# Input-projection start: the two-half load, split and product sequence extended from the first weight chunk to the first two

A Trainium2 kernel in raw Bass, reviewed for correctness before it was run.

## The reference

~~~python
import jax, jax.numpy as jnp
from jax import lax
import numpy as np
D_MODEL = 2048
BATCH = 1
SEQ = 256
DEPTH = 1
EPS = 1e-6
Q_BLOCK = 128
NEG = -1e30
MLA_HEADS = 8
MLA_Q_RANK = 512
MLA_KV_RANK = 256
MLA_NOPE = 128
MLA_ROPE = 64
MLA_V = 128
ROPE_THETA = 10000.0
NSA_HEADS = 16
NSA_KV_GROUPS = 2
NSA_HPG = NSA_HEADS // NSA_KV_GROUPS
NSA_DK = 64
NSA_DV = 64
CMP_LEN = 32
CMP_STRIDE = 16
CMP_HIDDEN = 256
SEL_LEN = 64
SEL_TOPK = 16
WINDOW = 512
FORCE_BONUS = 1e4
NSA_KV_WIDTH = NSA_KV_GROUPS * (NSA_DK + NSA_DV)
MIX_WIDTH = MLA_HEADS * MLA_V + NSA_HEADS * NSA_DV
MLP_HIDDEN = 4 * D_MODEL
IN_SIZES = (MLA_Q_RANK, MLA_KV_RANK, MLA_ROPE, NSA_HEADS * NSA_DK,
            NSA_KV_WIDTH, NSA_KV_WIDTH, NSA_KV_WIDTH, 3 * NSA_HEADS)
IN_WIDTH = sum(IN_SIZES)
kernel_name = "hybrid_mla_nsa_block"
def rmsnorm(x, w):
    xf = x.astype(jnp.float32)
    y = xf * lax.rsqrt(jnp.mean(xf * xf, axis=-1, keepdims=True) + EPS)
    return (y * w.astype(jnp.float32)).astype(x.dtype)
def _split_cols(t, sizes):
    offs = np.cumsum(sizes)[:-1].tolist()
    return jnp.split(t, offs, axis=-1)
def rope_cos_sin(positions, dim):
    inv = 1.0 / (ROPE_THETA ** (jnp.arange(0, dim, 2, dtype=jnp.float32) / dim))
    ang = positions.astype(jnp.float32)[..., None] * inv
    return jnp.cos(ang), jnp.sin(ang)
def apply_rope(x, cos, sin):
    xf = x.astype(jnp.float32)
    half = xf.shape[-1] // 2
    x1, x2 = xf[..., :half], xf[..., half:]
    return jnp.concatenate([x1 * cos - x2 * sin, x2 * cos + x1 * sin], axis=-1).astype(x.dtype)
def alibi_slopes(n):
    start = 2.0 ** (-8.0 / n)
    return start ** jnp.arange(1, n + 1, dtype=jnp.float32)
def masked_softmax(s, mask):
    p = jax.nn.softmax(jnp.where(mask, s, NEG), axis=-1)
    return jnp.where(mask, p, 0.0)
def mla_attention(c_q, c_kv, k_rope, positions, q_norm_w, w_uq, kv_norm_w, w_ukv):
    B, T, _ = c_q.shape
    q = (rmsnorm(c_q, q_norm_w) @ w_uq).reshape(B, T, MLA_HEADS, MLA_NOPE + MLA_ROPE)
    q_nope, q_pe = q[..., :MLA_NOPE], q[..., MLA_NOPE:]
    kv = (rmsnorm(c_kv, kv_norm_w) @ w_ukv).reshape(B, T, MLA_HEADS, MLA_NOPE + MLA_V)
    k_nope, v = kv[..., :MLA_NOPE], kv[..., MLA_NOPE:]
    cos, sin = rope_cos_sin(positions, MLA_ROPE)
    q_pe = apply_rope(q_pe, cos[:, :, None], sin[:, :, None])
    k_pe = apply_rope(k_rope, cos, sin)
    scale = (MLA_NOPE + MLA_ROPE) ** -0.5
    nb = T // Q_BLOCK
    qn_b = jnp.moveaxis(q_nope.reshape(B, nb, Q_BLOCK, MLA_HEADS, MLA_NOPE), 1, 0)
    qp_b = jnp.moveaxis(q_pe.reshape(B, nb, Q_BLOCK, MLA_HEADS, MLA_ROPE), 1, 0)
    kpos = jnp.arange(T)
    def block(args):
        i, qn, qp = args
        s = (jnp.einsum('bqhd,bkhd->bhqk', qn, k_nope)
             + jnp.einsum('bqhd,bkd->bhqk', qp, k_pe)).astype(jnp.float32) * scale
        qpos = i * Q_BLOCK + jnp.arange(Q_BLOCK)
        p = masked_softmax(s, kpos[None, :] <= qpos[:, None])
        return jnp.einsum('bhqk,bkhd->bqhd', p.astype(v.dtype), v)
    out = lax.map(block, (jnp.arange(nb), qn_b, qp_b))
    return jnp.moveaxis(out, 0, 1).reshape(B, T, MLA_HEADS * MLA_V)
def nsa_attention(q, kv_cmp, kv_slc, kv_win, gate_logits,
                  cmp_pos_k, cmp_pos_v, cmp_w1_k, cmp_w2_k, cmp_w1_v, cmp_w2_v):
    B, T, _ = q.shape
    G, HG = NSA_KV_GROUPS, NSA_HPG
    q = q.reshape(B, T, G, HG, NSA_DK)
    gates = jax.nn.sigmoid(gate_logits.astype(jnp.float32)).reshape(B, T, G, HG, 3).astype(q.dtype)
    def kv_split(kv):
        kv = kv.reshape(B, T, G, NSA_DK + NSA_DV)
        return kv[..., :NSA_DK], kv[..., NSA_DK:]
    k_c, v_c = kv_split(kv_cmp)
    k_s, v_s = kv_split(kv_slc)
    k_w, v_w = kv_split(kv_win)
    n_cmp = (T - CMP_LEN) // CMP_STRIDE + 1
    cmp_start = jnp.arange(n_cmp) * CMP_STRIDE
    cmp_end = cmp_start + CMP_LEN - 1
    tok_idx = cmp_start[:, None] + jnp.arange(CMP_LEN)[None, :]
    def compress(t, pos, w1, w2):
        blk = t[:, tok_idx] + pos[None, None, :, None, :]
        blk = blk.transpose(0, 1, 3, 2, 4).reshape(B, n_cmp, G, CMP_LEN * t.shape[-1])
        return jax.nn.gelu(blk @ w1) @ w2
    k_cmp = compress(k_c, cmp_pos_k, cmp_w1_k, cmp_w2_k)
    v_cmp = compress(v_c, cmp_pos_v, cmp_w1_v, cmp_w2_v)
    n_sel = T // SEL_LEN
    top_k = min(SEL_TOPK, n_sel)
    sel_start = jnp.arange(n_sel) * SEL_LEN
    overlap = ((cmp_start[:, None] <= sel_start[None, :] + SEL_LEN - 1)
               & (cmp_end[:, None] >= sel_start[None, :])).astype(jnp.float32)
    slopes = alibi_slopes(NSA_HEADS).reshape(G, HG)[None, :, :, None, None]
    k_s_g = k_s.transpose(0, 2, 1, 3)
    v_s_g = v_s.transpose(0, 2, 1, 3)
    k_w_pad = jnp.pad(k_w, ((0, 0), (WINDOW, 0), (0, 0), (0, 0)))
    v_w_pad = jnp.pad(v_w, ((0, 0), (WINDOW, 0), (0, 0), (0, 0)))
    scale = NSA_DK ** -0.5
    gather = jax.vmap(jax.vmap(lambda src, idx: src[idx]))
    blk_ids = jnp.arange(n_sel)
    nb = T // Q_BLOCK
    q_b = jnp.moveaxis(q.reshape(B, nb, Q_BLOCK, G, HG, NSA_DK), 1, 0)
    g_b = jnp.moveaxis(gates.reshape(B, nb, Q_BLOCK, G, HG, 3), 1, 0)
    def block(args):
        i, qb, gb = args
        qpos = i * Q_BLOCK + jnp.arange(Q_BLOCK)
        s = jnp.einsum('bqghd,bngd->bghqn', qb, k_cmp).astype(jnp.float32) * scale
        dist = qpos[:, None] - cmp_end[None, :]
        s = s - slopes * dist.astype(jnp.float32)
        p_c = masked_softmax(s, dist >= 0)
        o_c = jnp.einsum('bghqn,bngd->bqghd', p_c.astype(v_cmp.dtype), v_cmp)
        imp = jnp.einsum('bghqn,ns->bgqs', p_c, overlap)
        cur = qpos // SEL_LEN
        forced = ((blk_ids[None, :] == 0) | (blk_ids[None, :] == cur[:, None])
                  | (blk_ids[None, :] == cur[:, None] - 1)).astype(jnp.float32)
        score = jnp.where(blk_ids[None, :] <= cur[:, None], imp + FORCE_BONUS * forced, NEG)
        top_val, top_idx = lax.top_k(score, top_k)
        tok = (top_idx[..., None] * SEL_LEN + jnp.arange(SEL_LEN)).reshape(B, G, Q_BLOCK, top_k * SEL_LEN)
        blk_ok = jnp.repeat(top_val > NEG * 0.5, SEL_LEN, axis=-1)
        k_sel = gather(k_s_g, tok)
        v_sel = gather(v_s_g, tok)
        s = jnp.einsum('bqghd,bgqmd->bghqm', qb, k_sel).astype(jnp.float32) * scale
        dist = qpos[None, None, :, None] - tok
        s = s - slopes * dist[:, :, None].astype(jnp.float32)
        p_s = masked_softmax(s, ((dist >= 0) & blk_ok)[:, :, None])
        o_s = jnp.einsum('bghqm,bgqmd->bqghd', p_s.astype(v_sel.dtype), v_sel)
        kw = lax.dynamic_slice_in_dim(k_w_pad, i * Q_BLOCK, WINDOW + Q_BLOCK, axis=1)
        vw = lax.dynamic_slice_in_dim(v_w_pad, i * Q_BLOCK, WINDOW + Q_BLOCK, axis=1)
        kpos = i * Q_BLOCK - WINDOW + jnp.arange(WINDOW + Q_BLOCK)
        dist = qpos[:, None] - kpos[None, :]
        mask = (dist >= 0) & (dist < WINDOW) & (kpos[None, :] >= 0)
        s = jnp.einsum('bqghd,bkgd->bghqk', qb, kw).astype(jnp.float32) * scale
        s = s - slopes * dist.astype(jnp.float32)
        p_w = masked_softmax(s, mask)
        o_w = jnp.einsum('bghqk,bkgd->bqghd', p_w.astype(vw.dtype), vw)
        return gb[..., 0:1] * o_c + gb[..., 1:2] * o_s + gb[..., 2:3] * o_w
    out = lax.map(block, (jnp.arange(nb), q_b, g_b))
    return jnp.moveaxis(out, 0, 1).reshape(B, T, NSA_HEADS * NSA_DV)
def setup_inputs(seed: int = 0) -> dict:
    key = jax.random.key(seed)
    ks = jax.random.split(key, 24)
    f32 = jnp.float32
    def w(k, shape, fan_in):
        return jax.random.normal(k, shape, f32) * (fan_in ** -0.5)
    def gain(k, shape):
        return 1.0 + 0.02 * jax.random.normal(k, shape, f32)
    L = DEPTH
    return {
        "x": jax.random.normal(ks[0], (BATCH, SEQ, D_MODEL), f32),
        "positions": jnp.broadcast_to(jnp.arange(SEQ, dtype=jnp.int32), (BATCH, SEQ)),
        "attn_norm_w": gain(ks[1], (L, D_MODEL)),
        "w_in": w(ks[2], (L, D_MODEL, IN_WIDTH), D_MODEL),
        "mla_q_norm_w": gain(ks[3], (L, MLA_Q_RANK)),
        "mla_w_uq": w(ks[4], (L, MLA_Q_RANK, MLA_HEADS * (MLA_NOPE + MLA_ROPE)), MLA_Q_RANK),
        "mla_kv_norm_w": gain(ks[5], (L, MLA_KV_RANK)),
        "mla_w_ukv": w(ks[6], (L, MLA_KV_RANK, MLA_HEADS * (MLA_NOPE + MLA_V)), MLA_KV_RANK),
        "cmp_pos_k": 0.1 * jax.random.normal(ks[7], (L, CMP_LEN, NSA_DK), f32),
        "cmp_pos_v": 0.1 * jax.random.normal(ks[8], (L, CMP_LEN, NSA_DV), f32),
        "cmp_w1_k": w(ks[9], (L, CMP_LEN * NSA_DK, CMP_HIDDEN), CMP_LEN * NSA_DK),
        "cmp_w2_k": w(ks[10], (L, CMP_HIDDEN, NSA_DK), CMP_HIDDEN),
        "cmp_w1_v": w(ks[11], (L, CMP_LEN * NSA_DV, CMP_HIDDEN), CMP_LEN * NSA_DV),
        "cmp_w2_v": w(ks[12], (L, CMP_HIDDEN, NSA_DV), CMP_HIDDEN),
        "mla_out_norm_w": gain(ks[13], (L, MLA_HEADS * MLA_V)),
        "nsa_out_norm_w": gain(ks[14], (L, NSA_HEADS * NSA_DV)),
        "w_o": w(ks[15], (L, MIX_WIDTH, D_MODEL), MIX_WIDTH),
        "mlp_norm_w": gain(ks[16], (L, D_MODEL)),
        "w_up": w(ks[17], (L, D_MODEL, MLP_HIDDEN), D_MODEL),
        "w_down": w(ks[18], (L, MLP_HIDDEN, D_MODEL), MLP_HIDDEN),
        "final_norm_w": gain(ks[19], (D_MODEL,)),
    }
def reference(x, positions, attn_norm_w, w_in, mla_q_norm_w, mla_w_uq, mla_kv_norm_w, mla_w_ukv,
              cmp_pos_k, cmp_pos_v, cmp_w1_k, cmp_w2_k, cmp_w1_v, cmp_w2_v,
              mla_out_norm_w, nsa_out_norm_w, w_o, mlp_norm_w, w_up, w_down, final_norm_w):
    h = x
    for l in range(DEPTH):
        n = rmsnorm(h, attn_norm_w[l])
        proj = n @ w_in[l]
        c_q, c_kv, k_rope, q_nsa, kv_cmp, kv_slc, kv_win, gate_logits = _split_cols(proj, IN_SIZES)
        y_mla = mla_attention(c_q, c_kv, k_rope, positions, mla_q_norm_w[l], mla_w_uq[l],
                              mla_kv_norm_w[l], mla_w_ukv[l])
        y_nsa = nsa_attention(q_nsa, kv_cmp, kv_slc, kv_win, gate_logits,
                              cmp_pos_k[l], cmp_pos_v[l], cmp_w1_k[l], cmp_w2_k[l],
                              cmp_w1_v[l], cmp_w2_v[l])
        y = jnp.concatenate([rmsnorm(y_mla, mla_out_norm_w[l]),
                             rmsnorm(y_nsa, nsa_out_norm_w[l])], axis=-1)
        h = h + y @ w_o[l]
        n = rmsnorm(h, mlp_norm_w[l])
        h = h + jnp.square(jax.nn.relu(n @ w_up[l])) @ w_down[l]
    return rmsnorm(h, final_norm_w)
_drawn_inputs = setup_inputs
def setup_inputs(seed=0):
    import zlib
    import numpy as np
    out = dict(_drawn_inputs(seed))
    spreads = {}
    factors = {'mla_q_norm_w': 5.986,
     'mla_kv_norm_w': 3.747,
     'cmp_pos_k': 8.0,
     'mla_out_norm_w': 5.162,
     'nsa_out_norm_w': 5.519,
     'mlp_norm_w': 3.818,
     'final_norm_w': 2.929}
    for name, (base, spread) in spreads.items():
        noise = np.random.default_rng([zlib.crc32(name.encode()), seed]).standard_normal(out[name].shape)
        drawn = base * np.exp(spread * noise) if base else spread * noise
        out[name] = __import__('jax').numpy.asarray(drawn.astype(out[name].dtype))
    for name, factor in factors.items():
        out[name] = (out[name] * factor).astype(out[name].dtype)
    return out
~~~

## The kernel before

This version passed the check below.

Parts that the change does not touch are left out, as marked.

~~~python
from contextlib import ExitStack
import numpy as np
import concourse.bass as bass
from concourse import mybir
F32 = mybir.dt.float32
F32R = mybir.dt.float32r
I32 = mybir.dt.int32
ALU = mybir.AluOpType
ACT = mybir.ActivationFunctionType
AX = mybir.AxisListType
P = 128
T, D = 256, 2048
TT = T // P
KT = D // P
EPS = 1e-6
QR, KVR, NOPE, ROPE, MH, MV = 512, 256, 128, 64, 8, 128
NH, NG, DK = 16, 2, 64
CMP_LEN, CMP_STRIDE, CMP_HID = 32, 16, 256
NC = (T - CMP_LEN) // CMP_STRIDE + 1
WINDOW, SEL_LEN, SEL_TOPK = 512, 64, 16
assert T // SEL_LEN <= SEL_TOPK and WINDOW >= T
HID = 4 * D
CW = 832
BW = 816
OFF_Q = CW
OFF_B = CW + NH * DK
MLA_SCALE = float(NOPE + ROPE) ** -0.5
NSA_SCALE = float(DK) ** -0.5
HALF = ROPE // 2
SLOPE = [float(np.float32(2.0 ** (-8.0 / NH)) ** (h + 1)) for h in range(NH)]
BIG = 1e30
SEEN = 3 * P
TWO_PI = 2.0 * np.pi
# ... lines 34 to 36 left out
PI_IN = float(np.nextafter(np.float32(np.pi), np.float32(0)))
MAGIC = float(1.5 * 2 ** 23)
PRM = dict(attn=0, mlp=16, c=32, y=38, posk=54, posv=70)
NPRM = 86
C_IN, B_IN, UQ_PE, UQ_NOPE, UKV_K, UKV_V, WO_M, WO_N, MLP0 = 0, 8, 16, 17, 19, 20, 33, 41, 49
CMP = (21, 23, 25, 27)
A_IN = (22, 24, 26, 28, 29, 30, 31, 32)
RAW, SPLIT = 4, 2
G = 8
GC = 16
def raw_slot(c):
    return (c + 3) % RAW
def split_slot(c):
    return (c + 1) % SPLIT
STEPS = [("mla", h, h, 0) for h in range(MH)]
# ... lines 52 to 54 left out
NMLA = MH
LAG = 3
LASTSTEP = {s[1]: i for i, s in enumerate(STEPS)}
SOFT = {i: n for n, i in enumerate([i for i, s in enumerate(STEPS) if s[0] != "cmp"])}
PLAN = [("k", "keys"), ("k", "rotary")]
# ... lines 60 to 86 left out
HALVED = [i[0] for kind, i in PLAN if kind == "hi" and i[1] == 0]
FREED = list(range(CMP[0], A_IN[3]))
TURNS = ((0, 1, 2, 3), (4, 5, 6, 7))
def build(nc, a, out):
    with ExitStack() as ctx:
# ... lines 92 to 97 left out
        X_AT = (nc.sbuf_base + 31) // 32 * 32
# ... lines 99 to 102 left out
        YN_AT = Y_AT + 4 * 8 * 2 * T
# ... lines 104 to 106 left out
        KC_AT = YN_AT + 4 * 2 * 6 * T
# ... lines 108 to 157 left out
        ps = ctx.enter_context(nc.psum_tensor("ps", [P, 8, 512], F32))
# ... lines 159 to 163 left out
        def sems(*names):
            return [ctx.enter_context(nc.semaphore(n)) for n in names]
# ... lines 166 to 227 left out
            n = int(np.prod(chunk(c)[1]))
            return (0, n) if half is None else (half * n // 2, (half + 1) * n // 2)
        LOOP0 = MLP0 + 8
        assert raw_slot(LOOP0) == 0 and split_slot(LOOP0) == 0
        def loads(c):
            return sum(len(chunk(k)[0]) for k in range(c % RAW, c + 1, RAW))
        LOADS0 = [loads(LOOP0 - RAW + s) for s in range(RAW)]
        x_rows = a["x"][0].rearrange("(t p) d -> t p d", p=P)
        o_rows = out[0].rearrange("(t p) d -> t p d", p=P)
        block = ctx.enter_context(nc.Block())
        TABLE = [(a[name][0].rearrange("(r p) -> r p", p=P), row, n) for name, row, n in (
            ("mlp_norm_w", 16, 16), ("mla_q_norm_w", 32, 4), ("mla_kv_norm_w", 36, 2),
            ("mla_out_norm_w", 38, 8), ("nsa_out_norm_w", 46, 8))]
        TABLE += [(a[name][0].rearrange("(r two) d -> r (two d)", two=2), PRM[at], 16)
                  for name, at in (("cmp_pos_k", "posk"), ("cmp_pos_v", "posv"))]
        @block.sync
        def _(sp):
            sp.dma_start(prm0[:, :], a["attn_norm_w"][0].rearrange("(r p) -> r p", p=P)).then_inc(prm0_in, 16)
            def load_x(q):
                for t in range(TT):
                    part = slice(512 * q if q else 256, 512 * q + 512)
                    sp.dma_start(x_sb[:, t, part], x_rows[t][:, part]).then_inc(x_in[q], 16)
            for c in range(LOOP0):
                if c >= RAW:
                    sp.wait_ge(lo_done, c - RAW + 1)
                src, (b, w) = chunk(c)
                dst = raw[:, raw_slot(c), 0:b * w].rearrange("p (b w) -> p b w", b=b)
                if c == 0:
                    for k, landed in enumerate((head_in, raw_in[raw_slot(0)])):
                        sp.dma_start(dst[:, k, :], src[0][:, k, :]).then_inc(landed, 16)
                elif len(src) == 1:
                    sp.dma_start(dst, src[0]).then_inc(raw_in[raw_slot(c)], 16)
                else:
                    for k, piece in enumerate(src):
                        sp.dma_start(dst[:, k, :].rearrange("p (h e) -> p h e", h=piece.shape[1]), piece)\
                            .then_inc(raw_in[raw_slot(c)], 16)
                if c <= 3:
                    load_x(c)
                if c == RAW - 1:
                    for src, row, n in TABLE:
                        sp.dma_start(prm[row - KT:row - KT + n, :], src).then_inc(prm_in, 16)
                    sp.dma_start(posi[:, :], a["positions"].rearrange("b (t p) -> p (b t)", p=P),
                                  allow_slow_non_contiguous=True).then_inc(cst_in, 16)
                    sp.dma_start(invf[:, :], a["inv_freq"].rearrange("(o d) -> o d", o=1).broadcast_to((P, HALF))).then_inc(cst_in, 16)
                    for twice in range(2):
                        sp.dma_start(w2k[:, :, twice, :], a["cmp_w2_k"][0].rearrange("(k p) n -> p k n", p=P)).then_inc(w2_in, 16)
                    sp.dma_start(w2v[:, :, :], a["cmp_w2_v"][0].rearrange("(k p) n -> p k n", p=P)).then_inc(w2_in, 16)
                if c == WO_M + 4:
                    sp.wait_ge(y_lo, MH)
                    for t in range(TT):
                        sp.dma_start(h_sb[:, t, :], x_rows[t]).then_inc(h_in, 16)
            with sp.Fori(1, G) as g:
                for j in range(GC):
                    sp.wait_ge(lo_done, LOOP0 - GC + j - RAW + 1 + GC * g)
                    half, k = j // 8, j % 4
                    dst = raw[:, j % RAW, :].rearrange("p (a n) -> p a n", a=2 if j // 4 % 2 else 4)
                    if j // 4 % 2 == 0:
                        src = up[:, 4 * k:4 * k + 4, bass.ds(g, 1), half, :].rearrange("p a g n -> p a (g n)")
                    else:
                        k, n = 2 * k, half
                        src = dn[:, bass.ds(g - 1, 1), k:k + 2, 1024 * n:1024 * n + 1024].rearrange("p g a n -> p (g a) n")
                    sp.dma_start(dst, src).then_inc(raw_in[j % RAW], 16)
            for j in range(8):
                k, n = 2 * (j % 4), j // 4
                sp.wait_ge(lo_done, LOOP0 + GC * (G - 1) + j - RAW + 1)
                sp.dma_start(raw[:, j % RAW, :].rearrange("p (a n) -> p a n", a=2),
                             dn[:, G - 1, k:k + 2, 1024 * n:1024 * n + 1024]).then_inc(raw_in[j % RAW], 16)
            sp.wait_ge(w_used, LOOP0 + GC * (G - 1))
            sp.dma_start(fw[:, :], a["final_norm_w"].rearrange("(o d) -> o d", o=1).broadcast_to((P, D))).then_inc(fw_in, 16)
            sp.wait_ge(normed0, 1)
# ... lines 298 to 307 left out
        def _(pool):
# ... lines 309 to 380 left out
            for i in range(len(STEPS) + LAG + 1):
                if i == NMLA:
                    pool.wait_ge(w_used, WO_M)
                if i < len(STEPS) and STEPS[i][0] == "slc":
                    while made < min(NH, STEPS[i][2] + 2):
# ... lines 386 to 410 left out
        def sums_ready(eng, t, group, last):
            if t == 0:
                eng.wait_ge(first_done, group + 1)
            else:
                eng.wait_ge(w_used, last + 1)
        @block.scalar
        def _(act):
            for t in range(TT):
                act.dma_start(x_sb[:, t, 0:256], x_rows[t][:, 0:256]).then_inc(x_first, 16)
            act.wait_ge(consts, 1)
            act.activation(sink[:, 0:1], ones[:, :], ACT.Copy).then_inc(warm, 1)
            act.wait_ge(warm, 1)
            def split_hi(c, half=None):
                act.wait_ge(raw_in[raw_slot(c)], 16 * loads(c))
                if half == 0 and c - SPLIT in FREED:
                    act.wait_ge(w_half, c - SPLIT - FREED[0] + 1)
                elif c >= SPLIT:
                    act.wait_ge(w_used, c - SPLIT + 1)
                w0, w1 = columns(c, half)
                act.activation(w_hi[:, split_slot(c), w0:w1], raw[:, raw_slot(c), w0:w1], ACT.Copy)\
                    .then_inc(half_hi if half == 0 else hi_done, 1)
            def split_hi_loop(j, g):
                act.wait_ge(raw_in[j % RAW], 16 * (LOADS0[j % RAW] + j // RAW + 1 - GC // RAW) + 16 * (GC // RAW) * g)
                act.wait_ge(w_used, LOOP0 + j - GC - SPLIT + 1 + GC * g)
                act.activation(w_hi[:, j % SPLIT, :], raw[:, j % RAW, :], ACT.Copy).then_inc(hi_done, 1)
            def x_hi(k):
                act.wait_ge(xt_t, k + 1)
                act.activation(xT[:, 0, k, :], bank(4 + k % 4, T), ACT.Copy, scale=wcols[:, k:k + 1]).then_inc(xt_hi, 1)
            def c_hi(k):
                act.wait_ge(ct_t, k + 1)
                act.activation(cT[:, 0, k, :], bank(k % 4, T), ACT.Copy,
                               scale=wcols[:, PRM["c"] + k:PRM["c"] + k + 1]).then_inc(ct_hi, 1)
            def head_split_hi(b):
                act.wait_ge(raw_in[raw_slot(0)] if b else head_in, 16)
                act.activation(w_hi[:, split_slot(0), CW * b:CW * b + CW], raw[:, raw_slot(0), CW * b:CW * b + CW], ACT.Copy)\
                    .then_inc(hi_done if b else head_hi, 1)
            act.wait_ge(wcols_ok, 1)
            x_hi(0)
            head_split_hi(0)
            x_hi(1)
            head_split_hi(1)
            x_hi(2)
            x_hi(3)
            for c in range(1, 8):
                split_hi(c)
                if c > 1:
                    x_hi(2 * c)
                    x_hi(2 * c + 1)
                if c in (5, 6):
                    t = c - 5
                    act.wait_ge(x_first, 16 * TT)
                    for q in range(4):
                        act.wait_ge(x_in[q], 16 * TT)
                    if t:
                        act.wait_ge(ssq_ok, t)
                    act.activation(sink[:, :], x_sb[:, t, :], ACT.Square, accum_out=ssq[:, t:t + 1]).then_inc(ssq_ok, 1)
            split_hi(8)
            act.wait_ge(ang_ok, 1)
            act.activation(cs[:, :, :], angs[:, :, :], ACT.Sin).then_inc(sin_ok, 1)
            split_hi(9)
            act.wait_ge(rs_ok, 1)
            for t in range(TT):
                sums_ready(act, t, 0, B_IN - 1)
                act.activation(c_sb[:, t, :], flat[:, 1024 * t:1024 * t + CW], ACT.Copy, scale=r1[:, t:t + 1]).then_inc(act_free, 1)
            n = 2
            for t in range(TT):
                act.wait_ge(act_free, t + 1)
                for i, (lo, hi) in enumerate(((0, QR), (QR, QR + KVR))):
                    act.wait_ge(ssq_ok, n)
                    n += 1
                    act.activation(sink[:, lo:hi], c_sb[:, t, lo:hi], ACT.Square,
                                   accum_out=ssq[:, 2 + 2 * i + t:3 + 2 * i + t]).then_inc(ssq_ok, 1)
            act.wait_ge(wcols_ok, 2)
            for c in range(10, 18):
                split_hi(c)
# ... lines 486 to 498 left out
            act.wait_ge(kpe_ok, 2)
            act.wait_ge(w_used, UQ_PE + 1)
            for t in range(TT):
                act.activation(qpe[:, t, :], bank(t), ACT.Copy, scale=-MLA_SCALE).then_inc(qpe_out, 1)
            split_hi(19)
            for i, b0 in ((0, 2), (1, 4)):
                act.wait_ge(w_used, UQ_NOPE + i + 1)
                for j in range(2):
                    act.activation(qnT[:, 4 * i + 2 * j:4 * i + 2 * j + 2, :], pairs(bank(b0 + j)), ACT.Copy,
                                   scale=-MLA_SCALE).then_inc(qn_out, 1)
                split_hi(20 + i)
            act.wait_ge(blk_f, 1)
            act.wait_ge(w_used, UKV_V + 1)
            act.activation(blk[:, 0, :, :, :].rearrange("p y k n -> p (y k n)"),
                           blkf[:, :, :, :].rearrange("p y k n -> p (y k n)"), ACT.Copy).then_inc(blk_hi, 1)
            def slot(i):
                j = i - LAG
                if 0 <= j < len(STEPS):
# ... lines 517 to 519 left out
                    r, w = (NC, 512) if STEPS[j][0] == "cmp" else (P, SEEN)
                    act.activation(probT[0:r, j % 2, 0:w], bank(6, w, 0, r), ACT.Copy).then_inc(pt_out, 1)
                j = i - LAG - 1
                if j >= 0 and LASTSTEP[STEPS[j][1]] == j:
# ... lines 524 to 527 left out
                    if u >= 2:
                        act.wait_ge(y_lo, u - 1)
                        act.wait_ge(sq_sum, u - 1)
                    act.activation(ysb[:, u % 2, :], bank(7, T), ACT.Copy).then_inc(y_out, 1)
                    act.wait_ge(y_out, u + 1)
                    act.activation(yT[:, u, 0, :], ysb[:, u % 2, :], ACT.Copy,
# ... lines 534 to 542 left out
            for kind, i in PLAN:
# ... lines 544 to 547 left out
                elif i == "keys":
                    for j in range(2):
                        act.wait_ge(kv_t, j + 3)
                        act.activation(k2h[:, 2 * j:2 * j + 2, :], pairs(bank(j)), ACT.Copy).then_inc(k_hi, 1)
                elif i == "rotary":
                    for j in range(2):
                        act.wait_ge(qp_t, j + 1)
                        act.activation(qpT[:, 2 * j:2 * j + 2, :], pairs(bank(2 + j)), ACT.Copy).then_inc(qp_out, 1)
                elif i == "rotary_k":
                    act.wait_ge(qp_t, 3)
                    act.activation(kpT[:, :], bank(6, T), ACT.Copy).then_inc(qp_out, 1)
                elif i == "gelu":
                    act.wait_ge(w_used, CMP[3] + 1)
                    act.activation(h1a[:, :, :], ps[0:2 * NC, 4:6, 0:CMP_HID], ACT.Square).then_inc(g_sq, 1)
                    act.wait_ge(g_in, 1)
                    act.activation(h1c[:, :, :], h1b[:, :, :], ACT.Tanh, scale=float(np.sqrt(2 / np.pi))).then_inc(g_th, 1)
                elif i == "queries":
                    sums_ready(act, 0, 2, WO_M - 1)
                    act.activation(q_sb[:, 0, :], flat[:, 0:1024], ACT.Copy, scale=r1q[:, 0:1]).then_inc(q_in, 1)
                elif i == "turn_q":
                    for j in range(4):
                        act.wait_ge(q_t, j + 1)
                        for e in range(2):
                            r = slice(64 * e, 64 * e + 64)
                            act.activation(q2[r, e, 2 * j:2 * j + 2, :], pairs(ps[r, (j + 2) % 4, :]), ACT.Copy).then_inc(q_hi, 1)
                elif i == "soft":
                    act.wait_ge(cs_sub, 1)
# ... lines 575 to 585 left out
            def move_up(half, b, last, before):
                act.wait_ge(w_used, last + 1)
                if before is not None:
                    act.wait_ge(hd_lo, before)
                act.activation(hid[:, 4 * half:4 * half + 4, :], ps[:, b:b + 4, 0:T], ACT.Copy).then_inc(up_half, 1)
            def hidden_hi(pair, n, before):
                act.wait_ge(hid_ok, n)
                act.wait_ge(w_used, before)
                act.activation(hidT[:, 0, 2 * pair:2 * pair + 2, :], hid[:, 2 * pair:2 * pair + 2, :], ACT.Copy).then_inc(hd_hi, 1)
            for c in range(MLP0 + 1, LOOP0):
                split_hi(c)
# ... lines 597 to 619 left out
            def last_hidden_hi(pair):
                act.wait_ge(hid_ok, 2 * G - 1 + pair // 2)
                act.wait_ge(w_used, LOOP0 - GC + 12 + GC * (G - 1))
                act.activation(hidZ[:, 0, 2 * pair:2 * pair + 2, :], hid[:, 2 * pair:2 * pair + 2, :], ACT.Copy).then_inc(hd_hi, 1)
            with act.Fori(1, G - 1) as g:
                group_hi(g, False)
# ... lines 626 to 630 left out
            for j in range(1, 7):
                split_hi_loop(j, G)
            act.wait_ge(raw_in[7 % RAW], 16 * (LOADS0[7 % RAW] + 7 // RAW + 1 - GC // RAW) + 16 * (GC // RAW) * G)
            act.activation(w_end[:, 0, :], raw[:, 7 % RAW, :], ACT.Copy).then_inc(hi_done, 1)
            for t in range(TT):
                act.wait_ge(added, t + 1)
# ... lines 637 to 640 left out
            act.wait_ge(weighted, 1)
            act.activation(h_sb[:, 0, 0:1024], h_sb[:, 0, 0:1024], ACT.Copy, scale=rc[:, 0:1]).then_inc(normed0, 1)
            act.wait_ge(last_in, 2)
            square_sum(1, 1024, 1536, 15, 3)
# ... lines 645 to 648 left out
            for q in range(2):
                part = slice(512 * q, 512 * q + 512)
                act.activation(h_sb[:, 1, part], h_sb[:, 1, part], ACT.Copy, scale=rc[:, 1:2]).then_inc(normed0, 1)
            act.wait_ge(normed0, 3)
            act.dma_start(o_rows[1][:, 512:1024], h_sb[:, 1, 512:1024]).then_inc(stored, 16)
        @block.vector
        def _(dve):
            chain = [0]
            def link(ins):
                chain[0] += 1
                ins.then_inc(dve_c, 1)
                dve.wait_ge(dve_c, chain[0])
            def low(dst, src, high, scale=None):
                if scale is None:
                    return dve.tensor_tensor(dst, src, high.bitcast(F32), ALU.subtract)
                return dve.scalar_tensor_tensor(out=dst, in0=src, scalar=scale, in1=high.bitcast(F32), op0=ALU.mult, op1=ALU.subtract)
            def split_lo(c, half=None):
                if half == 0:
                    dve.wait_ge(half_hi, HALVED.index(c) + 1)
                else:
                    dve.wait_ge(hi_done, c + 1)
                w0, w1 = columns(c, half)
                m = low(w_lo[:, split_slot(c), w0:w1], raw[:, raw_slot(c), w0:w1], w_hi[:, split_slot(c), w0:w1])
                if half != 0:
                    m.then_inc(lo_done, 1)
            def split_lo_loop(j, g):
                dve.wait_ge(hi_done, LOOP0 - GC + j + 1 + GC * g)
                low(w_lo[:, j % SPLIT, :], raw[:, j % RAW, :], w_hi[:, j % SPLIT, :]).then_inc(lo_done, 1)
            def guess(y, square):
                yi = y.bitcast(I32)
                link(dve.tensor_scalar(yi, square.bitcast(I32), 1, None, ALU.logical_shift_right))
                return dve.tensor_scalar(yi, yi, -1.0, float(0x5F3759DF), ALU.mult, ALU.add)
            def x_lo(k):
                dve.wait_ge(xt_hi, k + 1)
                low(xT[:, 1, k, :], bank(4 + k % 4, T), xT[:, 0, k, :], wcols[:, k:k + 1]).then_inc(xt_lo, 1)
            def c_lo(k):
                dve.wait_ge(ct_hi, k + 1)
                low(cT[:, 1, k, :], bank(k % 4, T), cT[:, 0, k, :], wcols[:, PRM["c"] + k:PRM["c"] + k + 1]).then_inc(ct_lo, 1)
            dve.wait_ge(prm_t, 1)
            dve.tensor_copy(wcols[:, 0:KT], bank(7, KT)).then_inc(wcols_ok, 1)
            dve.wait_ge(wcols_ok, 1)
            for b in range(2):
                x_lo(b)
                dve.wait_ge(hi_done if b else head_hi, 1)
                part = slice(CW * b, CW * b + CW)
                low(w_lo[:, split_slot(0), part], raw[:, raw_slot(0), part], w_hi[:, split_slot(0), part])\
                    .then_inc(lo_done if b else head_lo, 1)
            x_lo(2)
            x_lo(3)
            for c in range(1, 8):
                split_lo(c)
                if c > 1:
                    x_lo(2 * c)
                    x_lo(2 * c + 1)
                if c == 7:
                    dve.wait_ge(ssq_ok, 2)
                    link(dve.tensor_scalar(ssq[:, 0:2], ssq[:, 0:2], 1.0 / D, EPS, ALU.mult, ALU.add))
                    guess(r1[:, :], ssq[:, 0:2]).then_inc(guessed, 1)
            dve.wait_ge(cst_in, 32)
            link(dve.tensor_copy(posf[:, :], posi[:, :]))
            for v in range(2):
                for t in range(TT):
                    m = dve.tensor_scalar(angs[:, v, t * HALF:(t + 1) * HALF], invf[:, :], posf[:, t:t + 1], None, ALU.mult)
            link(m)
            for v, quarter in ((0, 0.0), (1, 0.25)):
                m = dve.tensor_scalar(angk[:, v, :], angs[:, v, :], 1.0 / TWO_PI, quarter, ALU.mult, ALU.add)
            link(m)
            link(dve.tensor_scalar(angk[:, :, :], angk[:, :, :], MAGIC, None, ALU.add))
            link(dve.tensor_scalar(angk[:, :, :], angk[:, :, :], -MAGIC, None, ALU.add))
            for c in (C1, C2, C3):
                link(dve.scalar_tensor_tensor(out=angs[:, :, :], in0=angk[:, :, :], scalar=-c, in1=angs[:, :, :],
                                              op0=ALU.mult, op1=ALU.add))
            link(dve.tensor_scalar(angs[:, 1, :], angs[:, 1, :], float(np.pi / 2), None, ALU.add))
            dve.tensor_scalar(angs[:, :, :], angs[:, :, :], PI_IN, -PI_IN, ALU.min, ALU.max).then_inc(ang_ok, 1)
            split_lo(8)
            dve.wait_ge(prm_t, 2)
            dve.tensor_copy(wcols[:, KT:NPRM], bank(4, NPRM - KT)).then_inc(wcols_ok, 1)
            dve.wait_ge(wcols_ok, 2)
            split_lo(9)
            dve.wait_ge(ssq_ok, 6)
            link(dve.tensor_scalar(ssq[:, 2:4], ssq[:, 2:4], 1.0 / QR, EPS, ALU.mult, ALU.add))
# ... lines 730 to 772 left out
            split_lo(21)
            dve.wait_ge(w_used, UKV_K + 1)
            for j in range(4):
                dve.tensor_copy(knT[:, 2 * j:2 * j + 2, :], pairs(bank(j))).then_inc(kn_out, 1)
            dve.wait_ge(w_used, UKV_V + 1)
            dve.tensor_copy(v_sb[:, 0, :], flat[:, 2048:3072]).then_inc(v_out, 1)
            dve.wait_ge(blk_hi, 1)
            low(blk[:, 1, :, :, :].rearrange("p y k n -> p (y k n)"), blkf[:, :, :, :].rearrange("p y k n -> p (y k n)"),
                blk[:, 0, :, :, :].rearrange("p y k n -> p (y k n)")).then_inc(blk_ok, 1)
            dve.tensor_copy(v_sb[:, 1, :], flat[:, 3072:4096]).then_inc(v_out, 1)
            STEP_OF = {n: i for i, n in SOFT.items()}
            def slot(i):
# ... lines 785 to 813 left out
                if j >= 0 and LASTSTEP[STEPS[j][1]] == j:
                    u = STEPS[j][1]
                    dve.wait_ge(y_hi, u + 1)
                    low(yT[:, u, 1, :], ysb[:, u % 2, :], yT[:, u, 0, :], wcols[:, PRM["y"] + u:PRM["y"] + u + 1]).then_inc(y_lo, 1)
            def mean_square(part, dst):
                dve.wait_ge(ysum_t, part + 1)
# ... lines 820 to 836 left out
            for kind, i in PLAN:
# ... lines 838 to 841 left out
                elif i == "keys":
                    for j in range(2):
                        dve.wait_ge(k_hi, j + 1)
                        low(k2l[:, 2 * j:2 * j + 2, :], pairs(bank(j)), k2h[:, 2 * j:2 * j + 2, :]).then_inc(kv_out, 1)
                elif i == "gelu":
                    u = ps[0:2 * NC, 4:6, 0:CMP_HID]
# ... lines 848 to 862 left out
                elif i == "queries":
                    sums_ready(dve, 1, 2, WO_M - 1)
                    dve.wait_ge(rs_ok, 2)
                    dve.tensor_scalar(q_sb[:, 1, :], flat[:, 1024:2048], r1q[:, 1:2], None, ALU.mult).then_inc(q_in, 1)
                elif i == "turn_q":
                    for j in range(4):
                        for e in range(2):
                            r, other = slice(64 * e, 64 * e + 64), slice(64 - 64 * e, 128 - 64 * e)
                            dve.wait_ge(q_hi, 2 * j + e + 1)
                            low(q2[other, e, 2 * j:2 * j + 2, :], pairs(ps[r, (j + 2) % 4, :]), q2[r, e, 2 * j:2 * j + 2, :]).then_inc(q_lo, 1)
                elif i == "soft":
                    dve.wait_ge(cs_t, 1)
# ... lines 875 to 892 left out
            def turned_lo(k):
                dve.wait_ge(ht_hi, k + 1)
                low(xT[:, 1, k, :], bank(4 + k % 4, T), xT[:, 0, k, :], wcols[:, PRM["mlp"] + k:PRM["mlp"] + k + 1]).then_inc(ht_lo, 1)
            for c in range(WO_N + 4, MLP0):
                if c == WO_N + 4:
# ... lines 898 to 907 left out
            def add_down(n, group, last, before):
                for t in range(TT):
# ... lines 910 to 912 left out
                    c0 = 2048 + 1024 * t
                    dve.tensor_tensor(o, flat[:, c0:c0 + 1024], o, ALU.add).then_inc(dve_free, 1)
            def add_up(half, b, n, late=False):
                dve.wait_ge(up_half, n)
# ... lines 917 to 958 left out
            END = LOOP0 + GC * (G - 1)
# ... lines 960 to 976 left out
            split_lo_loop(6, G)
            dve.wait_ge(hi_done, END + 8)
            low(w_end[:, 1, :], raw[:, 7 % RAW, :], w_end[:, 0, :]).then_inc(lo_done, 1)
            def last_add(t, c0, c1):
                o = h_sb[:, t, c0:c1]
# ... lines 982 to 1022 left out
        def _(pe):
            def products(slot, shape, stationary, base, start, stop, free=None, only=None, freed=False):
# ... lines 1025 to 1045 left out
                if only in (None, blocks * TT - 1):
                    m.then_inc(w_used, 1)
            LOW, HIGH = (0, 1024), (2048, 3072)
            def stream(c, tiles, k0, base, start, stop, free=None, only=None):
                pe.wait_ge(lo_done, c + 1)
                products(split_slot(c), chunk(c)[1], lambda part, b, t: tiles(part, k0 + b, t), base, start, stop, free, only, c in FREED)
            def of_x(part, k, t):
                return xT[:, part, k, P * t:P * t + P]
            def of_c(part, k, t):
                return cT[:, part, k, P * t:P * t + P]
            def of_y(part, k, t):
                return yT[:, k, part, P * t:P * t + P]
            def turn_x(k):
                if k == 3:
                    pe.wait_ge(wcols_ok, 1)
                if k >= 4:
                    pe.wait_ge(xt_lo, k - 3)
                if k == 0:
                    pe.wait_ge(x_first, 16 * TT)
                elif k % 4 == 0 or k == 2:
                    pe.wait_ge(x_in[k // 4], 16 * TT)
                for t in range(TT):
                    m = pe.transpose(ps[:, 4 + k % 4, P * t:P * t + P], x_sb[:, t, P * k:P * k + P], ident[:, :])
                m.then_inc(xt_t, 1)
            def turn_c(k):
                if k >= 4:
                    pe.wait_ge(ct_lo, k - 3)
                for t in range(TT):
                    m = pe.transpose(ps[:, k % 4, P * t:P * t + P], c_sb[:, t, P * k:P * k + P], ident[:, :])
                m.then_inc(ct_t, 1)
            def keep_warm(n):
                for _ in range(n):
                    pe.transpose(bank(3, P), ident[:, :], ident[:, :])
            pe.wait_ge(consts, 1)
            keep_warm(4)
            pe.wait_ge(prm0_in, 16)
            pe.transpose(bank(7, KT), prm0[:, :], ident[0:KT, 0:KT]).then_inc(prm_t, 1)
            keep_warm(4)
            for k in range(2):
                turn_x(k)
            keep_warm(8)
            def head_products(b, part, w_part, start):
                for t in range(TT):
                    for n0, n1 in ((0, 512), (512, CW)):
                        m = pe.matmul(flat[:, LOW[t] + n0:LOW[t] + n1], of_x(part, b, t), w_part[:, split_slot(0), CW * b + n0:CW * b + n1],
                                      start=start, stop=False)
                return m
            pe.wait_ge(head_hi, 1)
            pe.wait_ge(xt_hi, 1)
            head_products(0, 0, w_hi, True)
            pe.wait_ge(xt_lo, 1)
            head_products(0, 1, w_hi, False)
            pe.wait_ge(head_lo, 1)
            head_products(0, 0, w_lo, False)
            for k in (2, 3):
                turn_x(k)
            pe.wait_ge(hi_done, 1)
            pe.wait_ge(xt_lo, 2)
            head_products(1, 0, w_hi, False)
            head_products(1, 1, w_hi, False)
            pe.wait_ge(lo_done, 1)
            head_products(1, 0, w_lo, False).then_inc(w_used, 1)
            for c in range(8):
                if c:
                    pe.wait_ge(xt_lo, 2 * c + 2)
                    stream(c, of_x, 2 * c, LOW, False, c == 7)
                for k in (2 * c + 4, 2 * c + 5):
                    if k < KT:
                        turn_x(k)
                if c == 6:
                    pe.wait_ge(xt_lo, KT)
                    pe.wait_ge(prm_in, 16 * len(TABLE))
                    pe.transpose(bank(4, NPRM - KT), prm[:, :], ident[0:NPRM - KT, 0:NPRM - KT]).then_inc(prm_t, 1)
            pe.wait_ge(wcols_ok, 2)
            for c in range(8):
                stream(B_IN + c, of_x, 2 * c, HIGH, c == 0, c == 7)
                if c == 4:
                    pe.wait_ge(c_norm, 1)
                    for k in range(4):
                        turn_c(k)
                if c == 5:
                    for k in range(4, 6):
                        turn_c(k)
            def heads(c, banks, nheads, k0, nk):
                pe.wait_ge(lo_done, c + 1)
                width = chunk(c)[1][1]
                s = split_slot(c)
                for h in range(nheads):
                    o = ps[:, banks[h // 2], T * (h % 2):T * (h % 2) + T]
                    for b in range(nk):
                        w = slice(b * width + P * h, b * width + P * h + P)
                        pe.matmul(o, w_hi[:, s, w], cT[:, 0, k0 + b, :], start=b == 0, stop=False)
                        pe.matmul(o, w_hi[:, s, w], cT[:, 1, k0 + b, :], start=False, stop=False)
                        m = pe.matmul(o, w_lo[:, s, w], cT[:, 0, k0 + b, :], start=False, stop=b == nk - 1)
                m.then_inc(w_used, 1)
            pe.wait_ge(ct_lo, 6)
            pe.wait_ge(lo_done, UQ_PE + 1)
            for b in range(4):
                for t in range(TT):
# ... lines 1145 to 1149 left out
                    m = pe.matmul(o, of_c(1, b, t), w_hi[:, s, w], start=False, stop=b == 3)
            m.then_inc(w_used, 1)
            heads(UQ_NOPE, (2, 3), 4, 0, 4)
            pe.wait_ge(act_free, 4)
# ... lines 1154 to 1167 left out
            pe.wait_ge(kv_out, 2)
            pe.wait_ge(lo_done, UKV_V + 1)
            s = split_slot(UKV_V)
            for b in range(2):
                for t, col in ((0, 2048), (1, 3072)):
                    for n in range(2):
# ... lines 1174 to 1177 left out
                        m = pe.matmul(o, of_c(1, 4 + b, t), w_hi[:, s, w], start=False, stop=b == 1)
            m.then_inc(w_used, 1)
            def sum_over_features(part):
                pe.wait_ge(sq_sum, MH * (part + 1))
# ... lines 1182 to 1185 left out
            SPANS = ((0, 0, P), (P, P, SEEN))
# ... lines 1187 to 1254 left out
            for kind, i in PLAN:
# ... lines 1256 to 1262 left out
                elif kind == "w":
                    if i == CMP[0]:
                        pe.wait_ge(blk_ok, 1)
                        pe.wait_ge(v_out, 1)
                    pe.wait_ge(lo_done, i + 1)
                    y, half, s = CMP.index(i) // 2, CMP.index(i) % 2, split_slot(i)
                    o = ps[0:2 * NC, 4 + y, 0:CMP_HID]
                    for b in range(8):
# ... lines 1271 to 1275 left out
                        if b == 3:
                            m.then_inc(w_half, 1)
                    m.then_inc(w_used, 1)
                elif kind == "q":
                    c, quarter = i
# ... lines 1281 to 1355 left out
            for c in range(WO_N + 4, MLP0):
                n, j = (c - WO_N) // 4, (c - WO_N) % 4
                stream(c, of_y, 8 + 2 * j, LOW, j == 0, j == 3, lambda t: pe.wait_ge(dve_free, 2 + 2 * n + t + 1))
                if WO_N + 5 <= c < MLP0 - 1:
                    if c == WO_N + 5:
# ... lines 1361 to 1364 left out
            def stream_loop(j, g, tiles, k0, base, start, stop, free=None):
                pe.wait_ge(lo_done, LOOP0 - GC + j + 1 + GC * g)
                products(j % SPLIT, (2, 1024), lambda part, b, t: tiles(part, k0 + b, t), base, start, stop, free)
            def of_hidden(part, k, t):
                return hidT[:, part, k, P * t:P * t + P]
            def up_products(slot, k0, b0, start, stop, free=None):
                for f in range(4):
                    if free is not None:
                        free(f)
                    for b in range(4):
# ... lines 1375 to 1377 left out
                        m = pe.matmul(ps[:, b0 + f, 0:T], w_lo[:, slot, w], xT[:, 0, k0 + b, :], start=False, stop=stop and b == 3)
                m.then_inc(w_used, 1)
            for j in range(8):
                if j < 4:
                    pe.wait_ge(ht_lo, 4 * j + 4)
                pe.wait_ge(lo_done, MLP0 + j + 1)
                up_products(split_slot(MLP0 + j), 4 * (j % 4), 4 * (j // 4), j % 4 == 0, j % 4 == 3,
                            lambda f: pe.wait_ge(dve_free, 7 + f // 2))
# ... lines 1386 to 1432 left out
_INS = ["x", "positions", "attn_norm_w", "w_in", "mla_q_norm_w", "mla_w_uq", "mla_kv_norm_w", "mla_w_ukv",
        "cmp_pos_k", "cmp_pos_v", "cmp_w1_k", "cmp_w2_k", "cmp_w1_v", "cmp_w2_v", "mla_out_norm_w",
        "nsa_out_norm_w", "w_o", "mlp_norm_w", "w_up", "w_down", "final_norm_w"]
def kernel(**inputs):
# ... lines 1437 to 1441 left out
    for name in _INS + ["inv_freq"]:
        v = freq if name == "inv_freq" else np.ascontiguousarray(inputs[name])
        arrays[f"in_{name}"] = v
        args[name] = nc.dram_tensor(f"in_{name}", v.shape, mybir.dt.from_np(v.dtype), kind="ExternalInput").ap()
    out = nc.dram_tensor("out", (1, T, D), F32, kind="ExternalOutput").ap()
# ... lines 1447 to 1450 left out
~~~

## The change

The kernel used to bring in chunk 0 of the input projection as two half-chunk DMAs, so that rounding, residual and matmuls could start when half of it had landed. The change treats chunk 1 the same way. SP issues two DMAs for each of the first two chunks, ACT and DVE split each half as it arrives, and PE consumes halves through a generalised `head_products(c, b, part, w_part)`. The transposes of x tiles 2 to 5 now stand in this loop.

~~~diff
--- before.py
+++ after.py
@@ -251,10 +251,10 @@
                 if c >= RAW:
                     sp.wait_ge(lo_done, c - RAW + 1)
                 src, (b, w) = chunk(c)
                 dst = raw[:, raw_slot(c), 0:b * w].rearrange("p (b w) -> p b w", b=b)
-                if c == 0:
-                    for k, landed in enumerate((head_in, raw_in[raw_slot(0)])):
+                if c < 2:
+                    for k, landed in enumerate((head_in, raw_in[raw_slot(c)])):
                         sp.dma_start(dst[:, k, :], src[0][:, k, :]).then_inc(landed, 16)
                 elif len(src) == 1:
                     sp.dma_start(dst, src[0]).then_inc(raw_in[raw_slot(c)], 16)
                 else:
@@ -439,24 +439,24 @@
             def c_hi(k):
                 act.wait_ge(ct_t, k + 1)
                 act.activation(cT[:, 0, k, :], bank(k % 4, T), ACT.Copy,
                                scale=wcols[:, PRM["c"] + k:PRM["c"] + k + 1]).then_inc(ct_hi, 1)
-            def head_split_hi(b):
-                act.wait_ge(raw_in[raw_slot(0)] if b else head_in, 16)
-                act.activation(w_hi[:, split_slot(0), CW * b:CW * b + CW], raw[:, raw_slot(0), CW * b:CW * b + CW], ACT.Copy)\
-                    .then_inc(hi_done if b else head_hi, 1)
+            def head_split_hi(c, b):
+                if b:
+                    act.wait_ge(raw_in[raw_slot(c)], 16)
+                else:
+                    act.wait_ge(head_in, 16 * c + 16)
+                part = slice(CW * b, CW * b + CW)
+                act.activation(w_hi[:, split_slot(c), part], raw[:, raw_slot(c), part], ACT.Copy).then_inc(hi_done if b else head_hi, 1)
             act.wait_ge(wcols_ok, 1)
-            x_hi(0)
-            head_split_hi(0)
-            x_hi(1)
-            head_split_hi(1)
-            x_hi(2)
-            x_hi(3)
-            for c in range(1, 8):
+            for c in range(2):
+                for b in range(2):
+                    x_hi(2 * c + b)
+                    head_split_hi(c, b)
+            for c in range(2, 8):
                 split_hi(c)
-                if c > 1:
-                    x_hi(2 * c)
-                    x_hi(2 * c + 1)
+                x_hi(2 * c)
+                x_hi(2 * c + 1)
                 if c in (5, 6):
                     t = c - 5
                     act.wait_ge(x_first, 16 * TT)
                     for q in range(4):
@@ -686,21 +686,19 @@
                 low(cT[:, 1, k, :], bank(k % 4, T), cT[:, 0, k, :], wcols[:, PRM["c"] + k:PRM["c"] + k + 1]).then_inc(ct_lo, 1)
             dve.wait_ge(prm_t, 1)
             dve.tensor_copy(wcols[:, 0:KT], bank(7, KT)).then_inc(wcols_ok, 1)
             dve.wait_ge(wcols_ok, 1)
-            for b in range(2):
-                x_lo(b)
-                dve.wait_ge(hi_done if b else head_hi, 1)
-                part = slice(CW * b, CW * b + CW)
-                low(w_lo[:, split_slot(0), part], raw[:, raw_slot(0), part], w_hi[:, split_slot(0), part])\
-                    .then_inc(lo_done if b else head_lo, 1)
-            x_lo(2)
-            x_lo(3)
-            for c in range(1, 8):
+            for c in range(2):
+                for b in range(2):
+                    x_lo(2 * c + b)
+                    dve.wait_ge(hi_done if b else head_hi, c + 1)
+                    part = slice(CW * b, CW * b + CW)
+                    low(w_lo[:, split_slot(c), part], raw[:, raw_slot(c), part], w_hi[:, split_slot(c), part])\
+                        .then_inc(lo_done if b else head_lo, 1)
+            for c in range(2, 8):
                 split_lo(c)
-                if c > 1:
-                    x_lo(2 * c)
-                    x_lo(2 * c + 1)
+                x_lo(2 * c)
+                x_lo(2 * c + 1)
                 if c == 7:
                     dve.wait_ge(ssq_ok, 2)
                     link(dve.tensor_scalar(ssq[:, 0:2], ssq[:, 0:2], 1.0 / D, EPS, ALU.mult, ALU.add))
                     guess(r1[:, :], ssq[:, 0:2]).then_inc(guessed, 1)
@@ -1083,31 +1081,30 @@
             keep_warm(4)
             for k in range(2):
                 turn_x(k)
             keep_warm(8)
-            def head_products(b, part, w_part, start):
+            def head_products(c, b, part, w_part):
                 for t in range(TT):
                     for n0, n1 in ((0, 512), (512, CW)):
-                        m = pe.matmul(flat[:, LOW[t] + n0:LOW[t] + n1], of_x(part, b, t), w_part[:, split_slot(0), CW * b + n0:CW * b + n1],
-                                      start=start, stop=False)
+                        m = pe.matmul(flat[:, LOW[t] + n0:LOW[t] + n1], of_x(part, 2 * c + b, t),
+                                      w_part[:, split_slot(c), CW * b + n0:CW * b + n1],
+                                      start=c == 0 and b == 0 and part == 0 and w_part is w_hi, stop=False)
                 return m
-            pe.wait_ge(head_hi, 1)
-            pe.wait_ge(xt_hi, 1)
-            head_products(0, 0, w_hi, True)
-            pe.wait_ge(xt_lo, 1)
-            head_products(0, 1, w_hi, False)
-            pe.wait_ge(head_lo, 1)
-            head_products(0, 0, w_lo, False)
-            for k in (2, 3):
-                turn_x(k)
-            pe.wait_ge(hi_done, 1)
-            pe.wait_ge(xt_lo, 2)
-            head_products(1, 0, w_hi, False)
-            head_products(1, 1, w_hi, False)
-            pe.wait_ge(lo_done, 1)
-            head_products(1, 0, w_lo, False).then_inc(w_used, 1)
-            for c in range(8):
-                if c:
+            for c in range(2):
+                for b in range(2):
+                    pe.wait_ge(hi_done if b else head_hi, c + 1)
+                    pe.wait_ge(xt_hi, 2 * c + b + 1)
+                    head_products(c, b, 0, w_hi)
+                    pe.wait_ge(xt_lo, 2 * c + b + 1)
+                    head_products(c, b, 1, w_hi)
+                    pe.wait_ge(lo_done if b else head_lo, c + 1)
+                    m = head_products(c, b, 0, w_lo)
+                    if b == 0:
+                        for k in (2 * c + 2, 2 * c + 3):
+                            turn_x(k)
+                m.then_inc(w_used, 1)
+            for c in range(1, 8):
+                if c > 1:
                     pe.wait_ge(xt_lo, 2 * c + 2)
                     stream(c, of_x, 2 * c, LOW, False, c == 7)
                 for k in (2 * c + 4, 2 * c + 5):
                     if k < KT:
~~~

## The check

The check is the build for the chip, then a run in the instruction-level simulator with its race detector on. The run must end, and the outputs must be finite and agree with the reference within bounds. The ways it can end:

A. it passes
B. a data race: two accesses to the same memory (SBUF, PSUM or DRAM) that nothing orders, a PSUM bank conflict among them
C. a semaphore race: a wait that different increments can meet, or an increment or clear that is not ordered with a wait and can change what the wait sees
D. deadlock or hang: instructions wait on each other for ever, whether the build finds the cycle, the simulator stops, or the run times out
E. NaN or inf turns up in an output or on the way
F. wrong values: finite, but they differ from the reference by more than the check allows
G. a read of memory that was never written or still holds another tile's data, or an access out of bounds
H. the build refuses the kernel: no space, an operand or instruction that the hardware rules do not allow, or a check of the builder such as low-precision accumulation
I. the chip stops the program with an error

## The review, before the run

**DMA completion counts (most risk).** The load loop now runs its split branch under `if c < 2:` with `enumerate((head_in, raw_in[raw_slot(c)]))`.
- `raw_slot(0)` is 3 and `raw_slot(1)` is 0, so the second halves keep separate semaphores. Each gets 16, and `loads(c)` still counts one load for each of these two chunks, so later `raw_in` waits are unchanged.
- The first halves of both chunks raise the same `head_in`, 16 each.
- ACT waits `act.wait_ge(head_in, 16 * c + 16)`: 16 for chunk 0, then 32 for chunk 1.

The question is what orders the second `head_in` DMA after the wait for 16. SP issues chunk 0's halves, then `load_x(0)`, then chunk 1's halves. Its only wait in this loop is under `if c >= RAW`, and RAW is 4, so nothing holds chunk 1 back. Both `head_in` DMAs can be in flight before ACT reaches its first wait.

A DMA's 16 is made of separate increments from up to 16 engines. The Trainium skill's page "DMA: Bandwidth & Descriptors" says completion is not FIFO per issuing engine, and that two in-flight DMAs on one semaphore can pass a wait before the first has landed. For example, 12 increments from chunk 0 and 4 from chunk 1 make 16. ACT would then read `raw[:, raw_slot(0), 0:CW]` with part of it missing.

The wait for 32 is sound, because it needs both DMAs. The wait for 16 is not.

The rest of the visible code avoids this pattern. `x_in[q]` is one semaphore per quarter and is waited at `16 * TT`. `x_first` and `prm_in` are waited at their full counts, and `cst_in` at 32. A `raw_in` slot is reloaded only after `lo_done`. The old `head_in` had one DMA. No passing line shows that two DMAs on one queue may share a semaphore with a partial wait.

**Engine semaphores.** `head_hi` and `hi_done` come only from ACT, `head_lo` and `lo_done` only from DVE. Each reaches 1 for chunk 0 and 2 for chunk 1. Waits at `c + 1` match, and `split_lo(2)` waits for `hi_done` 3. Safe.

**Progress.**
- PE turns x tiles 0 and 1, then 2 and 3 after (0,0), 4 and 5 after (1,0), and 6 and 7 in the c=1 trip of the next loop.
- ACT's `x_hi(2)` needs `xt_t` 3, which PE reaches after `head_lo` 1. DVE gives that from `head_hi` 1.
- `x_hi(3)` needs `xt_t` 4, which is already issued. `turn_x(4)` and `turn_x(5)` need `xt_lo` 1 and 2; `turn_x(6)` and `turn_x(7)` need 3 and 4. No cycle.
- `w_used` still rises once per chunk, because `m.then_inc(w_used, 1)` sits outside the `b` loop.

**Buffer reuse.** Split slots 1 and 0 are fresh for chunks 0 and 1. `split_hi(2)` waits for `w_used` 1 and `split_hi(3)` for 2. Raw slots 3 and 0 are reloaded only after `lo_done` 1 and 2, raised by the second half. DVE runs in order, so the first half is covered. Safe.

**PSUM.** Accumulators occupy banks 0 to 3, and x transposes rotate over banks 4 to 7 behind `xt_lo`. Tile 3 waits for `wcols_ok` before reusing bank 7. `start` is true only for c=0, b=0, part 0, `w_hi`, once per bank. `stream(2)` onward has `start=False`, and chunk 7 stops. Safe.

**Shapes and numerics.** The half slices `CW * b` match the (2, CW) layout and `of_x(part, 2 * c + b, t)` picks the matching x tile. The same three products are summed for each half, so values do not change beyond rounding if the loads are ordered.

**Least trust:** the wait for `head_in` at 16 while both DMAs that raise it may be in flight. A simulator that treats one queue as ordered would pass this. A detector that asks which increments can satisfy the wait should object before any value matters.

Chances: A 15%, B 5%, C 74%, D 2%, E 0.5%, F 1%, G 1%, H 1%, I 0.5%.
Forecast: C

## The result

The version failed with a semaphore race.

~~~text
SemaphoreRace: Activation (I-757) waits for semaphore $122 head_in >= 16, which can be met by SP (I-135) (incremented it to 16) and also by SP (I-139) (incremented it to 32): on hardware the wait may pass after either.
~~~

## The repair

A later version passed the same check. Against the failing version:

~~~diff
--- before.py
+++ after.py
@@ -163,18 +163,19 @@
             return ap.rearrange("p (k t) -> p k t", k=2)
         def sems(*names):
             return [ctx.enter_context(nc.semaphore(n)) for n in names]
         x_in = sems("x_in0", "x_in1", "x_in2", "x_in3")
         x_first, = sems("x_first")
         raw_in = sems(*[f"raw_in{n}" for n in range(RAW)])
         prm0_in, prm_in, cst_in, w2_in, h_in, fw_in, stored = sems("prm0_in", "prm_in", "cst_in", "w2_in", "h_in", "fw_in", "stored")
         hi_done, half_hi, lo_done, w_used, w_half = sems("hi_done", "half_hi", "lo_done", "w_used", "w_half")
         first_done, head_in, head_hi, head_lo = sems("first_done", "head_in", "head_hi", "head_lo")
+        next_in, = sems("next_in")
         act_free, dve_free = sems("act_free", "dve_free")
         pool_c, dve_c = sems("pool_c", "dve_c")
         consts, warm, tables, prm_t, wcols_ok = sems("consts", "warm", "tables", "prm_t", "wcols_ok")
         xt_t, xt_hi, xt_lo, ct_t, ct_hi, ct_lo = sems("xt_t", "xt_hi", "xt_lo", "ct_t", "ct_hi", "ct_lo")
         ssq_ok, rs_ok, ang_ok, sin_ok = sems("ssq_ok", "rs_ok", "ang_ok", "sin_ok")
         c_norm, kpe_ok, qpe_out, qpr_ok, qn_out, kn_out, v_out = sems(
             "c_norm", "kpe_ok", "qpe_out", "qpr_ok", "qn_out", "kn_out", "v_out")
         kv_t, kv_out, qp_t, qp_out, blk_f, blk_hi, blk_ok = sems(
             "kv_t", "kv_out", "qp_t", "qp_out", "blk_f", "blk_hi", "blk_ok")
@@ -247,19 +248,19 @@
                 for t in range(TT):
                     part = slice(512 * q if q else 256, 512 * q + 512)
                     sp.dma_start(x_sb[:, t, part], x_rows[t][:, part]).then_inc(x_in[q], 16)
             for c in range(LOOP0):
                 if c >= RAW:
                     sp.wait_ge(lo_done, c - RAW + 1)
                 src, (b, w) = chunk(c)
                 dst = raw[:, raw_slot(c), 0:b * w].rearrange("p (b w) -> p b w", b=b)
                 if c < 2:
-                    for k, landed in enumerate((head_in, raw_in[raw_slot(c)])):
+                    for k, landed in enumerate(((head_in, next_in)[c], raw_in[raw_slot(c)])):
                         sp.dma_start(dst[:, k, :], src[0][:, k, :]).then_inc(landed, 16)
                 elif len(src) == 1:
                     sp.dma_start(dst, src[0]).then_inc(raw_in[raw_slot(c)], 16)
                 else:
                     for k, piece in enumerate(src):
                         sp.dma_start(dst[:, k, :].rearrange("p (h e) -> p h e", h=piece.shape[1]), piece)\
                             .then_inc(raw_in[raw_slot(c)], 16)
                 if c <= 3:
                     load_x(c)
@@ -435,22 +436,19 @@
                 act.activation(w_hi[:, j % SPLIT, :], raw[:, j % RAW, :], ACT.Copy).then_inc(hi_done, 1)
             def x_hi(k):
                 act.wait_ge(xt_t, k + 1)
                 act.activation(xT[:, 0, k, :], bank(4 + k % 4, T), ACT.Copy, scale=wcols[:, k:k + 1]).then_inc(xt_hi, 1)
             def c_hi(k):
                 act.wait_ge(ct_t, k + 1)
                 act.activation(cT[:, 0, k, :], bank(k % 4, T), ACT.Copy,
                                scale=wcols[:, PRM["c"] + k:PRM["c"] + k + 1]).then_inc(ct_hi, 1)
             def head_split_hi(c, b):
-                if b:
-                    act.wait_ge(raw_in[raw_slot(c)], 16)
-                else:
-                    act.wait_ge(head_in, 16 * c + 16)
+                act.wait_ge(raw_in[raw_slot(c)] if b else (head_in, next_in)[c], 16)
                 part = slice(CW * b, CW * b + CW)
                 act.activation(w_hi[:, split_slot(c), part], raw[:, raw_slot(c), part], ACT.Copy).then_inc(hi_done if b else head_hi, 1)
             act.wait_ge(wcols_ok, 1)
             for c in range(2):
                 for b in range(2):
                     x_hi(2 * c + b)
                     head_split_hi(c, b)
             for c in range(2, 8):
                 split_hi(c)
~~~

## Which parts matter

Each of these was run through the same check:

- only the part of the repair at lines 172 to 172 (from `act_free, dve_free = sems("act_free", "dve_free")`) of the failing version: failed with a semaphore race, as before
- the repair without its part at lines 256 to 256 (from `for k, landed in enumerate((head_in, raw_in[raw_slot(c)])):`) of the failing version: failed with a semaphore race, as before
- the repair without its part at lines 444 to 447 (from `if b:`) of the failing version: deadlocked ("DeadlockException: Deadlock detected! / simulate(): machine quiescent with 32 timeline(s) still parked — deadlock: /   core 0 I-164: parked on SemWait { wait: SyncWait { sync_type: semaphore, id: 118, ant_name: Some("lo_done"), wait_mode: sem_ge_imm, wait_value: Some(2), wait_reg: None }, receive_overhead_ns: 0 }")

## Why

**The fault.** Two DMAs raise the same semaphore, both can be in flight, and one wait asks for only the first one's share. Three places make it up:

- SP's load loop widens its branch to `if c < 2:` and keeps `head_in` as the first entry of `enumerate((head_in, raw_in[raw_slot(c)]))`. The first halves of chunk 0 and chunk 1 therefore both end in `.then_inc(head_in, 16)`.
- The only wait in that part of the loop is `sp.wait_ge(lo_done, c - RAW + 1)` under `if c >= RAW`, and `RAW` is 4. Nothing holds back the trip c = 1.
- ACT waits `act.wait_ge(head_in, 16 * c + 16)`, which is 16 for chunk 0 and 32 for chunk 1.

**The order of events.** SP issues five DMAs without a wait:

1. chunk 0, first half, on `head_in`;
2. chunk 0, second half, on `raw_in[3]`;
3. and 4. the two transfers of `load_x(0)` on `x_in[0]`;
5. chunk 1, first half, on `head_in`.

The message names SP I-135 and I-139, four apart. That spacing fits the first and fifth of these.

The simulated run took the semaphore to 16 with the first and to 32 with the second. ACT never tells SP that its wait for 16 has passed before SP issues the second DMA. Either increment can satisfy that wait, and this is what the tool reports. The wait for 32 needs both DMAs and is not the one named.

**The repair.** It adds a semaphore `next_in` and changes both ends:

- The SP line becomes `((head_in, next_in)[c], raw_in[raw_slot(c)])`, so `head_in` again has one DMA behind it.
- The ACT line becomes `act.wait_ge(raw_in[raw_slot(c)] if b else (head_in, next_in)[c], 16)`, so chunk 1's first half is awaited where it is now counted.
- The declaration `next_in, = sems("next_in")` supplies the name that the other two lines use.

**What the runs of parts decide.**

- The declaration alone failed with the same race, so it cures nothing by itself.
- The repair without the SP line also failed with the race. `head_in` still had two DMAs behind its wait for 16. In that version `next_in` is never raised either, but the race was what the check reported.
- The repair without the ACT line deadlocked, with no race reported. In code order, ACT finishes chunk 0 and reaches `head_split_hi(1, 0)`. It waits there for `head_in` at 32, which now stops at 16.
- ACT therefore never raises `head_hi` to 2, which DVE waits for in its trip c = 1, b = 0. DVE's second `lo_done` increment lies beyond that wait, so `lo_done` stays at 1. The printed parked wait is for `lo_done` at 2. The message does not name its engine, and waits for that value stand in both SP's and PE's code.

So the SP line removes the race, and the ACT line makes the wait match it. Both are needed, with the declaration under them. This is a cure and not a silencing: the bytes each wait guards are now the only bytes whose landing can meet it.

The reordered halves in ACT, DVE and PE, and the generalised `head_products`, are unchanged by the repair and passed with it. The evidence does not settle whether the failing version's values would have come out right.

## On a chip

Yes, it could do harm. The Trainium skill's page "DMA: Bandwidth & Descriptors" says a DMA's 16 is a sum of separate increments from the engines that carry it, and that two DMAs in flight on one semaphore can fill a wait before the first has landed, with stale data seen on trn2. Here ACT could then round part of chunk 0's first half from bytes not yet loaded; no chip run of this kernel is shown, so how often is unknown.

## The review in hindsight

The review forecast C and named the very wait that the tool reported. The deciding step was asking what orders the second `head_in` DMA after the wait for 16. It answered from the code: "Its only wait in this loop is under `if c >= RAW`, and RAW is 4, so nothing holds chunk 1 back."

It then separated the two waits correctly: 32 needs both DMAs, 16 does not. It also compared the rest of the visible kernel, where semaphores fed by several DMAs in flight are waited at their full counts. That showed the new use of `head_in` to be the exception.

The review's conclusion that the engine semaphores, turn order, buffers and PSUM groups were safe agrees with the repaired version, which keeps all of them and passes. One slip is without effect: the quoted sentence overlooks `sp.wait_ge(y_lo, MH)`, which the same loop reaches at `c == WO_M + 4`, long after the trip c = 1.

## What to carry to other kernels

When a load is copied to a second trip or a second chunk, list every DMA that raises its semaphore and find what keeps the next one from starting before the earlier wait has passed. If nothing does, and nothing makes its issuer wait until the earlier DMA has landed, a wait for less than the full total is unsound even though the counts add up: give each DMA in flight its own semaphore, or wait only for the sum. Change the increment and the wait together. In this kernel, changing only the wait left the race, and changing only the increment turned it into a deadlock.
